# A change to a kernel

A Trainium2 kernel in Tile for eight cores. Each change is traced through the code before it is run; then its result is given, and at the end why.

## The inputs

From the reference program:

~~~python
D_MODEL = 1024
BATCH = 1
SEQ = 1024
DEPTH = 1
RWKV_HEADS = 8
RWKV_HEAD_DIM = 64
RWKV_WIDTH = RWKV_HEADS * RWKV_HEAD_DIM
DECAY_LORA = 64
AAA_LORA = 64
GATE_LORA = 160
RWKV_SIZES = (RWKV_WIDTH, RWKV_WIDTH, RWKV_WIDTH, DECAY_LORA, AAA_LORA, GATE_LORA)
RWKV_COLS = sum(RWKV_SIZES)
RWKV_GN_EPS = 64e-5
LRU_WIDTH = 512
LRU_BLOCKS = 8
LRU_BLOCK_DIM = LRU_WIDTH // LRU_BLOCKS
CONV_WIDTH = 4
LRU_C = 8.0
ATTN_HEAD_DIM = 64
DILATION_PAIRS = ((128, 1), (512, 4), (2048, 16))
N_GROUPS = len(DILATION_PAIRS)
HEADS_PER_GROUP = 4
ATTN_HEADS = N_GROUPS * HEADS_PER_GROUP
ATTN_WIDTH = ATTN_HEADS * ATTN_HEAD_DIM
ATTN_OUT_WIDTH = HEADS_PER_GROUP * ATTN_HEAD_DIM
BLK = 128
N_BUCKETS = 32
MAX_DISTANCE = 2048
NEG_INF = -1e30
N_BRANCHES = 3
D_FF = 4 * D_MODEL
RMS_EPS = 1e-6
IN_SIZES = (RWKV_COLS, LRU_WIDTH, LRU_WIDTH, ATTN_WIDTH, ATTN_WIDTH, ATTN_WIDTH, N_BRANCHES * D_MODEL)
D_IN = sum(IN_SIZES)
kernel_name = 'hybrid_rwkv7_rglru_dilated_attn_block'
~~~

The reference program's inputs, by name, type and shape, before any split over the cores:

~~~text
x: bfloat16 [1, 1024, 1024]
rel_bias: bfloat16 [32, 12]
norm_mix_g: bfloat16 [1, 1024]
w_in: bfloat16 [1, 1024, 8224]
rwkv_mu: bfloat16 [1, 1824]
rwkv_w0: bfloat16 [1, 512]
rwkv_w_up: bfloat16 [1, 64, 512]
rwkv_a0: bfloat16 [1, 512]
rwkv_a_up: bfloat16 [1, 64, 512]
rwkv_g_up: bfloat16 [1, 160, 512]
rwkv_k_k: bfloat16 [1, 512]
rwkv_k_a: bfloat16 [1, 512]
rwkv_r_k: bfloat16 [1, 8, 64]
rwkv_ln_g: bfloat16 [1, 512]
rwkv_ln_b: bfloat16 [1, 512]
proj_a: bfloat16 [1, 512, 1024]
conv_w: bfloat16 [1, 4, 512]
conv_b: bfloat16 [1, 512]
lru_wa: bfloat16 [1, 8, 64, 64]
lru_ba: bfloat16 [1, 512]
lru_wx: bfloat16 [1, 8, 64, 64]
lru_bx: bfloat16 [1, 512]
lru_lambda: bfloat16 [1, 512]
proj_b: bfloat16 [1, 512, 1024]
q_norm_g: bfloat16 [1, 64]
k_norm_g: bfloat16 [1, 64]
proj_c: bfloat16 [1, 256, 1024]
w_out: bfloat16 [1, 1024, 1024]
norm_mlp_g: bfloat16 [1, 1024]
mlp_up: bfloat16 [1, 1024, 4096]
mlp_down: bfloat16 [1, 4096, 1024]
~~~

## The kernel

This version passes the check below. Parts that the changes do not touch are left out, as marked.

~~~python
import math
import ml_dtypes
import numpy as np
import concourse.bass as bass
from concourse import mybir
BF = mybir.dt.bfloat16
F32 = mybir.dt.float32
AF = mybir.ActivationFunctionType
OP = mybir.AluOpType
GROUPS = [list(range(8))]
KAP = math.exp(-0.5)
NP_BF = ml_dtypes.bfloat16
CORES = ("core_a", "core_b", "hbm")
L0, L1 = 1152, 384
LT_ALL = L0 + 2 * L1
def input_shard_spec():
    row = (None, CORES)
    return {
        "rwkv_k_k": row,
        "rwkv_k_a": row,
        "rwkv_r_k": (None, CORES, None),
        "rwkv_ln_g": row,
# ... lines 23 to 31 left out
def _t5(dist):
    d = np.maximum(dist, 0)
    large = 16 + (
        np.log(np.maximum(d, 1).astype(np.float32) / np.float32(16))
        / np.float32(math.log(2048 / 16))
        * np.float32(16)
    ).astype(np.int32)
    large = np.minimum(large, 31)
    return np.where(d < 16, d, large)
# ... lines 41 to 67 left out
def kernel(tc, ins, outs):
    nc = tc.nc
    out = outs[0][0]
    V, S, P, T = nc.vector, nc.scalar, nc.gpsimd, nc.tensor
# ... lines 72 to 91 left out
    def sb(shape, dt, name, tag=None, bufs=None):
        kw = {}
        if tag:
            kw["tag"] = tag
        if bufs:
            kw["bufs"] = bufs
        return pool.tile(shape, dt, name=name, **kw)
    def pg(name, dt=F32, n=512):
        return pp.tile([128, n], dt, name=name, tag="g", bufs=4)
    def pf(name, dt=F32, n=512):
        return pp.tile([128, n], dt, name=name, tag="f", bufs=2)
    def pw_(name, dt=F32, n=512):
        return pp.tile([128, n], dt, name=name, tag="w", bufs=2)
    def mm(o, lhsT, rhs, start=True, stop=True, skip=False):
        return T.matmul(o, lhsT=lhsT, rhs=rhs, start=start, stop=stop, skip_group_check=skip)
    def after(b, a, dep=None):
        tc.add_manual_dep(b.ins, a.ins.name, dep or order_dep, reason="order")
    wslot = lambda name, dt=BF, n=4096: wp.tile([128, n], dt, name=name, tag="w", bufs=10)
# ... lines 110 to 118 left out
    wlru = slot_c[:, 1024:2048].rearrange("p (i k c) -> p i k c", i=2, k=8)
    lora = slot_c[:, 2048:4096].rearrange("p (i c) -> p i c", i=4)
    wup, aup, gup1, gup2 = lora[0:65, 0], lora[0:65, 1], lora[:, 2], lora[0:32, 3]
# ... lines 122 to 140 left out
    prow2b = sb([13, 64], BF, "prow2b")
    wm = sb([128, 512], BF, "wm", tag="sq")
    V.memset(wm[:], 0.0)
    apid = nc.scalar.partition_id()
# ... lines 145 to 163 left out
    def cblk(i):
        return cb[:, i * 128 : (i + 1) * 128]
    ident = cblk(0)
    m_3 = cb[:, 128:512].rearrange("p (a t) -> p a t", a=3)
    m_lvl = {d: cblk(4 + i) for i, d in enumerate((1, 2, 4, 8, 16, 32, 64))}
    bd1, bdm, flip, cent, m_1t = (cblk(i) for i in range(11, 16))
    hT = sb([128, 8, 128], BF, "hT", tag="Reff")
    hp = sb([128, 8], BF, "hp")
    ss = sb([128, 4], F32, "ss")
    scr = sb([128, 1024], BF, "scr", tag="Tb", bufs=3)
    sq_act = S.activation(scr[:, 0:512], xs[:, 0:512], AF.Square, accum_out=ss[:, 0:1])
    for a_, b_ in ((slice(0, 3), mu3), (slice(3, 4), ins["rwkv_k_k"][:, :]), (slice(4, 5), ins["rwkv_k_a"][:, :])):
        after(lda(out=prow2[a_, :], in_=b_), sq_act)
    V.tensor_tensor_reduce(
        out=scr[:, 512:1024], in0=xs[:, 512:1024], in1=xs[:, 512:1024], scale=1.0, scalar=0.0,
        op0=OP.mult, op1=OP.add, accum_out=ss[:, 2:3],
    )
# ... lines 181 to 183 left out
    V.scalar_tensor_tensor(out=ms[:, 0:1], in0=ss[:, 2:3], scalar=1.0 / 1024, in1=ms[:, 0:1], op0=OP.mult, op1=OP.add)
# ... lines 185 to 197 left out
    for q in range(2):
        pt = pg("pt_x")
        for j in range(4):
            for e in range(2):
# ... lines 202 to 205 left out
        if q == 0:
# ... lines 207 to 209 left out
            )
        else:
            for j in range(4):
                ev_act = S.activation(hT[:, 4 + j, :], pt[:, j * 128 : (j + 1) * 128], AF.Copy, scale=par[:, 4 + j : 5 + j])
    epsr = sb([128, 1], F32, "epsr")
    epsg = sb([128, 1], F32, "epsg")
# ... lines 216 to 226 left out
    sp8 = sb([128, 8], F32, "sp8")
    S.activation(sp8[:], par[:, 8:16], AF.Square, accum_out=ss[:, 1:2])
    ps_p = pf("ps_p")
    after(mm(ps_p[:, 0:1], ones_f[:], ss[:, 1:2]), x_mm)
# ... lines 231 to 235 left out
    V.scalar_tensor_tensor(out=hp[:], in0=par[:, 8:16], scalar=rsp[:], in1=par[:, 0:8], op0=OP.mult, op1=OP.mult)
# ... lines 237 to 239 left out
        with tc.collective(replica_groups=GROUPS, stream="gx%d" % q, shared_outs=[ev], sems=1) as cc:
# ... lines 241 to 245 left out
    def cload(out, in_, eng=None):
        d = (eng or nc.sync).dma_start(out=out, in_=in_)
        tc.add_manual_dep(d.ins, chain[-3].ins.name, sync_dep, reason="throttle")
        chain.append(d)
    cload(wr[:, 0], in_=w_in_k[:, :, bass.ds(pid * 64, 64)])
    cload(gup1, in_=ins["rwkv_g_up"][0, 0:128, :])
    cload(gup2, in_=ins["rwkv_g_up"][0, 128:160, :])
    cload(wr[:, 2], in_=w_in_k[:, :, bass.ds(pid * 64 + 1024, 64)])
    def warm(n, src, behind):
        ps = pw_("ps_warm")
        for i in range(n):
            after(mm(ps[:], src[:, 0:128], src[:, 0:512], skip=True), behind)
    one_mu = sb([128, 6], F32, "one_mu")
    V.tensor_scalar(one_mu[:, 3:6], par[:, 16:19], -1.0, 1.0, op0=OP.mult, op1=OP.add)
    g1act = sb([128, 128], BF, "g1act")
    g2act = sb([32, 128], BF, "g2act")
    snd1 = sb([64, 8, 2, 128], BF, "snd1", tag="th")
    sndg = sb([64, 8, 128], BF, "sndg", tag="lf")
    rcv1 = slot_i[0:64, 0:2048].rearrange("p (q r t) -> p q r t", q=2, r=8)
    rcvg = slot_i[0:64, 2048:3072].rearrange("p (r t) -> p r t", r=8)
    tanh_last = [None]
    def lora_in(i, c0, m):
        zl = pg("zl")
        for k in range(8):
            mm(zl[0:m, 1:129], wl[:, k, c0 : c0 + m], hT[:, k, :], start=(k == 0), stop=(k == 7), skip=True)
        for k in range(8):
            mm(zl[0:m, 0:1], wl[:, k, c0 : c0 + m], hp[:, k : k + 1], start=False, stop=(k == 7), skip=True)
        t1 = sb([128, 128], F32, "lt1", tag="lt1", bufs=2)
        S.activation(t1[0:m, :], zl[0:m, 1:129], AF.Copy, scale=one_mu[0:m, 3 + i : 4 + i])
        f = sb([128, 128], F32, "lfx", tag="lfx", bufs=2)
        if i == 0:
            V.scalar_tensor_tensor(
                out=f[0:64], in0=zl[0:64, 0:128], scalar=par[0:64, 16:17], in1=t1[0:64], op0=OP.mult, op1=OP.add
            )
            V.scalar_tensor_tensor(
                out=aact[0:64, :], in0=zl[64:128, 0:128], scalar=par[64:128, 16:17], in1=t1[64:128], op0=OP.mult, op1=OP.add
            )
            S.activation(wact[0:64, :], f[0:64], AF.Tanh)
        else:
            V.scalar_tensor_tensor(
                out=f[0:m], in0=zl[0:m, 0:128], scalar=par[0:m, 16 + i : 17 + i], in1=t1[0:m], op0=OP.mult, op1=OP.add
            )
            tanh_last[0] = S.activation(f[0:m], f[0:m], AF.Tanh, scale=0.5)
            dst = g1act if i == 1 else g2act
            V.tensor_scalar(dst[:], f[0:m], 0.5, 0.5, op0=OP.mult, op1=OP.add)
    def lora_up(qi):
        pu = pg("pu")
        for h2 in range(4):
            o = pu[:, h2 * 128 : (h2 + 1) * 128]
            cs = slice(h2 * 128, (h2 + 1) * 128)
            if qi == 0:
                mm(o, wup[:, cs], wact[:])
            elif qi == 1:
                mm(o, aup[:, cs], aact[:])
            else:
                after(mm(o, gup1[:, cs], g1act[:], stop=False), z_last)
                mm(o, gup2[:, cs], g2act[:], start=False)
        if qi < 2:
            tu = sb([128, 512], F32, "tu", tag="f4", bufs=4)
            tu_act = S.activation(tu[:], pu[:], AF.Tanh, scale=0.5)
            for e in range(2):
                o_ = V.tensor_scalar(
                    snd1[:, e::2, qi, :],
                    tu[64 * e : 64 * e + 64, :].rearrange("p (h t) -> p h t", h=4),
                    0.5, 0.5, op0=OP.mult, op1=OP.add,
                )
            return o_
        for e in range(2):
            a_ = S.activation(
                sndg[:, e::2, :], pu[64 * e : 64 * e + 64, :].rearrange("p (h t) -> p h t", h=4), AF.Copy,
            )
        return a_
    lora_in(0, 0, 128)
    lora_up(0)
    snd1_op = lora_up(1)
    with tc.collective(replica_groups=GROUPS, stream="lo", shared_outs=[rcv1], sems=1) as cc:
        inc = cc.remote_dma_broadcast_einops(
            rcv1, snd1[:], remote_sem=cc.sems[0], rearrange="R p S q f -> S p q R f"
        )
        cc.wait_inc(cc.sems[0], inc, acquire=[rcv1])
    chain[:] = [snd1_op] * 3
    for row, n, src in (
        (0, 1, ins["rwkv_r_k"][0]), (1, 1, ins["rwkv_ln_g"][:, :]), (2, 1, ins["rwkv_ln_b"][:, :]),
        (3, 4, ins["conv_w"][0]), (7, 1, ins["conv_b"][:, :]), (8, 1, ins["lru_ba"][:, :]), (9, 1, ins["lru_bx"][:, :]),
        (10, 1, ins["lru_lambda"][:, :]), (11, 1, ins["q_norm_g"][:, :]), (12, 1, ins["k_norm_g"][:, :]),
    ):
        after(ldp(out=prow2b[row : row + n, :], in_=src), snd1_op)
    cload(cb[:, 128:], in_=c_cb[:, 128:])
    for i in range(2):
        cload(wlru[:, i], in_=w_in_k[:, :, bass.ds(pid * 64 + 1824 + i * 512, 64)])
    for i, (kind, g) in enumerate([(0, 0), (0, 1), (0, 2), (1, 1), (1, 2), (2, 1), (2, 2), (1, 0), (2, 0)]):
        cload(
            watt[:, :, i * 64 : (i + 1) * 64] if i < 7 else watt0[:, :, (i - 7) * 64 : (i - 6) * 64],
            w_in_k[:, :, bass.ds(hg * 64 + (2848 + 768 * kind + 256 * g), 64)],
        )
    cload(ohs, in_=c_oh[bass.ds(pid % 2, 1), :, :].rearrange("o b l -> (o b) l"))
    cload(
        tabl[0:32, :].unsqueeze(2),
        ins["rel_bias"][:, :].rearrange("b (g h) -> b g h", g=3)[:, :, bass.ds(hg, 1)],
    )
    for s in range(2):
        r = slice(64 * s, 64 * s + 64)
        cload(wa_bd[r, r], ins["lru_wa"][0, 0])
        cload(wx_bd[r, r], ins["lru_wx"][0, 0])
    for b in range(3):
        cload(wg[:, b], w_in_k[:, :, bass.ds(pid * 128 + 5152 + 1024 * b, 128)])
    cload(prow3[:], in_=ins["norm_mlp_g"].rearrange("o (k p) -> (o k) p", p=128))
    cload(idf[:], in_=c_id[:, :])
    lora_in(1, 128, 128)
    lora_in(2, 256, 32)
    t2_last = [None]
    def t2_mm(w, name, ps_of=None):
        ps = (ps_of or pg)(name)
        for k in range(8):
            for s in range(2):
                t2_last[0] = mm(
                    ps[64 * s : 64 * s + 64, :],
                    w[:, k, :], every[:, k, 4 * s : 4 * s + 4, :].rearrange("p r t -> p (r t)"), start=(k == 0), stop=(k == 7),
                )
        return ps
    lo, hi = slice(0, 64), slice(64, 128)
    lerp_act = {}
    z_rkv = {i: None for i in range(3)}
    def lerp(i):
        ps = z_rkv[i]
        t1 = sb([128, 512], F32, "t1", tag="f4", bufs=4)
        lerp_act[i] = S.activation(t1[:], ps[:], AF.Copy, scale=one_mu[:, i : i + 1])
        f = sb([128, 512], BF, "rkv%d" % i)
        ops = [
            V.scalar_tensor_tensor(
                out=f[:, 1:512], in0=ps[:, 0:511], scalar=pc(i), in1=t1[:, 1:512], op0=OP.mult, op1=OP.add
            ),
            V.tensor_copy(f[lo, 0:1], t1[lo, 0:1]),
            V.scalar_tensor_tensor(
                out=f[hi, 0:1], in0=ps[lo, 511:512], scalar=pc(i, lo), in1=t1[hi, 0:1], op0=OP.mult, op1=OP.add
            ),
        ]
        if i != 1:
            late(*ops)
        return f
    def late(*ops):
        for o in ops:
            after(o, bt_op)
    ps_p2 = pf("ps_p2")
    for e in range(2):
        mm(ps_p2[64 * e : 64 * e + 64, 0:5], prow2[:], ident[0:5, 0:5])
    pa2 = sb([128, 18], F32, "pa2")
    V.tensor_copy(pa2[:, 0:5], ps_p2[:, 0:5])
    def pc(i, r=slice(0, 128)):
        return pa2[r, i : i + 1]
    V.tensor_scalar(one_mu[:, 0:3], pa2[:, 0:3], -1.0, 1.0, op0=OP.mult, op1=OP.add)
    z_rkv[1] = t2_mm(wr[:, 1], "z_rkv", pg)
    z_rkv[0] = t2_mm(wr[:, 0], "z_rkv", pf)
    z_rkv[2] = t2_mm(wr[:, 2], "z_rkv", pf)
    z_last = t2_last[0]
    snd1_act = lora_up(2)
    with tc.collective(replica_groups=GROUPS, stream="lg", shared_outs=[rcvg], sems=1) as cc:
        inc = cc.remote_dma_broadcast_einops(
            rcvg, sndg[:], remote_sem=cc.sems[0], rearrange="R p S f -> S p R f"
        )
        cc.wait_inc(cc.sems[0], inc, acquire=[rcvg])
    f_k = lerp(1)
    sq = sb([128, 512], BF, "sq", tag="sq")
    S.activation(sq[:], f_k[:], AF.Square, scale=pc(3))
    ps_ss = pg("ps_ss")
    mm(ps_ss[:], bd1, sq[:])
    lag = sb([128, 3, 512], BF, "lag")
    def lag_copy(qi):
        src = rcvg if qi == 2 else rcv1[:, qi]
        for s in range(2):
            o_ = V.tensor_copy(
                lag[64 * s : 64 * s + 64, qi].rearrange("p (r t) -> p r t", r=4), src[:, 4 * s : 4 * s + 4, :]
            )
            if qi == 2:
                late(o_)
    lag_copy(0)
    lam, aa, gg = lag[:, 0, :], lag[:, 1, :], lag[:, 2, :]
    Gc = sb([128, 512], F32, "Gc", tag="f4", bufs=4)
    V.tensor_tensor_scan(
        out=Gc[:], data0=rmask[:].rearrange("p a b -> p (a b)"), data1=lam, initial=0.0, op0=OP.mult, op1=OP.add
    )
    G4 = Gc[:].rearrange("p (q t) -> p q t", q=4)
    X = sb([128, 512], F32, "X", tag="f4", bufs=4)
    V.scalar_tensor_tensor(
        out=X[:].rearrange("p (q t) -> p q t", q=4), in0=G4[:, :, 127:128].to_broadcast([128, 4, 128]),
        scalar=-0.5, in1=G4, op0=OP.mult, op1=OP.add,
    )
    X3 = sb([128, 512], F32, "X3", tag="f4", bufs=4)
    V.tensor_sub(X3[:], X[:], lam)
    e1 = sb([128, 512], BF, "e1", tag="e1")
    e2 = sb([128, 512], BF, "e2", tag="e2")
    e3 = sb([128, 512], BF, "e3", tag="e3")
    set6 = S.preload_act_table_set("natural_log_exp_and_others")
    after(set6, tanh_last[0])
    e_acts = [
        S.activation(e3[:], X3[:], AF.Exp, scale=-KAP),
        S.activation(e2[:], X[:], AF.Exp, scale=KAP),
    ]
    for e in e_acts:
        after(e, set6)
    def wload(src, a, b, name, m=4, t=None):
        t = wslot(name)[:] if t is None else t
        v = t[:, 0 : a * b].rearrange("p (a b) -> p a b", a=a)
        m = min(m, a)
        for i in range(m):
            cload(v[:, i * a // m : (i + 1) * a // m], src[:, i * a // m : (i + 1) * a // m])
        return v
    ssc = sb([128, 512], F32, "ssc", tag="ssc")
    V.tensor_scalar_max(ssc[:], ps_ss[:], 1e-24)
    inv = ssc
    a6 = S.activation(inv[:], ssc[:], AF.Ln, scale=float(2**17))
    kk_act = S.activation(inv[:], inv[:], AF.Exp, scale=-0.5, bias=lnc[:])
    e_acts.append(S.activation(e1[:], X[:], AF.Exp, scale=-KAP))
    after(e_acts[-1], kk_act)
    kkn = sb([128, 512], BF, "kkn", tag="kkn")
    V.scalar_tensor_tensor(out=kkn[:], in0=f_k[:], scalar=pc(3), in1=inv[:], op0=OP.mult, op1=OP.mult)
    AR = sb([128, 4, 2, 128], BF, "AR")
    def q4(t):
        return t.rearrange("p (q t) -> p q t", q=4)
    V.scalar_tensor_tensor(
        out=AR[:, :, 0, :], in0=q4(kkn[:]), scalar=-1.0, in1=q4(e3[:]), op0=OP.mult, op1=OP.mult
    )
    bk = sb([128, 512], BF, "bk", tag="bk")
    lag_copy(1)
    V.tensor_mul(bk[:], kkn[:], aa)
    Bt = sb([128, 512], BF, "Bt")
    bt_op = V.tensor_mul(Bt[:], bk[:], e2[:])
    LT = slot_h[:, 0 : 1024].rearrange("p (a b) -> p a b", a=8)
    Mb = slot_h[:, 1024 : 2048].rearrange("p (a b) -> p a b", a=8)
    MTb = slot_h[:, 2048 : 3072].rearrange("p (a b) -> p a b", a=8)
    idr = ident.unsqueeze(1).to_broadcast([128, 4, 128])
    def c4(t):
        return t.rearrange("p (c t) -> p c t", c=4)
    Tb = sb([128, 8, 128], BF, "Tb", tag="Tb", bufs=3)
    TbT = sb([128, 8, 128], BF, "TbT", tag="Tb", bufs=3)
    for h in range(2):
        hs = slice(64 * h, 64 * h + 64)
        cs = slice(4 * h, 4 * h + 4)
        pl = pg("ps_L")
        for q in range(4):
            mm(pl[:, q * 128 : (q + 1) * 128], AR[hs, q, 0, :], Bt[hs, q * 128 : (q + 1) * 128])
        V.tensor_tensor(out=Tb[:, cs, :], in0=c4(pl[:]), in1=m_lvl[1].unsqueeze(1).to_broadcast([128, 4, 128]), op=OP.mult)
        pl = pg("ps_LT")
        for q in range(4):
            lvl_mm = mm(pl[:, q * 128 : (q + 1) * 128], Bt[hs, q * 128 : (q + 1) * 128], AR[hs, q, 0, :])
        lt_act = S.activation(LT[:, cs, :], c4(pl[:]), AF.Copy)
        V.tensor_tensor(out=TbT[:, cs, :], in0=c4(pl[:]), in1=m_1t.unsqueeze(1).to_broadcast([128, 4, 128]), op=OP.mult)
        V.tensor_tensor(out=Mb[:, cs], in0=Tb[:, cs, :], in1=idr, op=OP.add)
        V.tensor_tensor(out=MTb[:, cs], in0=TbT[:, cs, :], in1=idr, op=OP.add)
    AX = slot_h[:, 3072 : 4096].rearrange("p (a b) -> p a b", a=8)
    Btok = slot_i[:, 3072 : 3584].rearrange("p (a b) -> p a b", a=8)
    Ktok = slot_i[:, 3584 : 4096].rearrange("p (a b) -> p a b", a=8)
    Vtok = slot_j[:, 0 : 512].rearrange("p (a b) -> p a b", a=8)
    def tok_copies():
        for src, dst in ((f_v, Vtok), (None, AX), (Bt, Btok), (Kt, Ktok)):
            pt = pg("pt_tok", BF)
            for q in range(4):
                i_ = AR[:, q, 0, :] if src is None else src[:, q * 128 : (q + 1) * 128]
                T.transpose(pt[:, q * 128 : (q + 1) * 128], i_, ident)
            o = (AX[:, :, 0:64] if dst is AX else dst[:]).rearrange("p (s q) j -> p q s j", s=2)
            S.activation(o, pt[:].rearrange("p (q s j) -> p q s j", q=4, s=2), AF.Copy)
    RT = slot_i[:, 0 : 3072].rearrange("p (a c b) -> p a c b", a=8, c=3)
    def masked_a(c):
        s, q = c // 4, c % 4
        hs = slice(64 * s, 64 * s + 64)
        pa = pg("ps_A")
        mm(pa[:, 0:128], Bt[hs, q * 128 : (q + 1) * 128], AR[hs, q, 1, :])
        mm(pa[:, 128:384], Kt[hs, q * 128 : (q + 1) * 128], AR[hs, q, :, :])
        V.tensor_tensor(
            out=RT[:, c], in0=pa[:, 0:384].rearrange("p (a t) -> p a t", a=3), in1=m_3, op=OP.mult
        )
    def par_cols(t, d, e):
        return t.rearrange("p (n e d) -> p n e d", e=2, d=d)[:, :, e, :]
    def par_cols4(t, d, e):
        return t.rearrange("p c (n e d) -> p c n e d", e=2, d=d)[:, :, :, e, :]
    tbs = {}
    def level_t(d, h):
        nb = 64 // d
        if h == 0:
            tbs[d] = sb([128, 8, 128], BF, "Tb", tag="Tb", bufs=3)
            P.memset(tbs[d][:], 0.0)
        pt = pg("ps_T")
        for c in range(4):
            mm(
# ... lines 530 to 533 left out
        if nb == 1:
# ... lines 535 to 537 left out
            )
        else:
            o = V.tensor_tensor(
                out=par_cols4(tbs[d][:, hs, :], d, 0), in0=pt[:, 0:256].rearrange("p (c n d) -> p c n d", c=4, d=d),
# ... lines 542 to 544 left out
    def level_m(d, h):
        hs = slice(4 * h, 4 * h + 4)
        tb = tbs[d]
        ps = pg("ps_M")
        def cv(a, c):
            return ps[:, a + c * 64 : a + (c + 1) * 64].rearrange("p (n d) -> p n d", d=d)
        def hv(a):
            return ps[:, a : a + 256].rearrange("p (c n d) -> p c n d", c=4, d=d)
        mm(hv(256), ident, par_cols4(MTb[:, hs], d, 1), skip=True)
        if d < 64:
            mm(hv(0), ident, par_cols4(Mb[:, hs], d, 0), start=False, skip=True)
            for c in range(4):
                g = 4 * h + c
                mm(cv(0, c), MTb[:, g, :], par_cols(tb[:, g, :], d, 0), start=False, skip=True)
        for c in range(4):
            g = 4 * h + c
            last = mm(cv(256, c), tb[:, g, :], par_cols(MTb[:, g, :], d, 1), start=False, skip=True)
        act = None
        if d < 64:
            act = S.activation(par_cols4(Mb[:, hs], d, 0), hv(0), AF.Copy)
        if h == 0:
            S.activation(par_cols4(MTb[:, hs], d, 1), hv(256), AF.Copy)
        else:
            V.tensor_copy(par_cols4(MTb[:, hs], d, 1), hv(256))
        return last, act
    level_t(2, 0)
# ... lines 571 to 574 left out
    level_t(4, 1)
    f_r = lerp(0)
    f_v = lerp(2)
    one_ka = sb([128, 1], F32, "one_ka")
    o_ = V.tensor_scalar(one_ka[:], pc(4), -1.0, 1.0, op0=OP.mult, op1=OP.add)
    km = sb([128, 512], BF, "km")
    late(o_, V.tensor_scalar(km[:], aa, pc(4), one_ka[:], op0=OP.mult, op1=OP.add))
    V.tensor_mul(km[:], km[:], f_k[:])
    Kt = sb([128, 512], BF, "Kt")
    V.tensor_mul(Kt[:], km[:], e2[:])
    V.tensor_mul(AR[:, :, 1, :], q4(f_r[:]), q4(e1[:]))
    lag_copy(2)
    em = sb([128, 4], F32, "em")
    em_act = S.activation(em[:].unsqueeze(2), G4[:, :, 127:128], AF.Exp, scale=-0.5 * KAP)
    after(em_act, kk_act)
    em64 = sb([64, 8], F32, "em64")
    late(V.tensor_copy(em64[:, 0:4], em[lo, :]), V.tensor_copy(em64[:, 4:8], em[hi, :]))
# ... lines 592 to 594 left out
    for e in range(2):
        after(mm(ps_p2b[64 * e : 64 * e + 64, 0:13], prow2b[:], ident[0:13, 0:13]), lvl_mm)
    V.tensor_copy(pa2[:, 5:18], ps_p2b[:, 0:13])
    hb = sb([128, 2], F32, "hb")
    V.tensor_scalar_mul(hb[:], pa2[:, 13:15], 0.5)
    c1 = sb([128, 4], F32, "c1")
    V.scalar_tensor_tensor(out=c1[:, 0:1], in0=pc(15), scalar=-1.0, in1=pc(15), op0=OP.mult, op1=OP.max)
    after(S.activation(c1[:, 0:1], c1[:, 0:1], AF.Exp, scale=-1.0), lt_act)
    one_t = ones_f[:, 0:1]
    sp_act = S.activation(c1[:, 0:1], c1[:, 0:1], AF.Ln, bias=one_t)
    V.tensor_scalar(c1[:, 1:2], pc(15), -1.0, 0.0, op0=OP.mult, op1=OP.max)
    V.tensor_add(c1[:, 2:3], c1[:, 0:1], c1[:, 1:2])
    V.tensor_scalar_mul(c1[:, 3:4], c1[:, 2:3], 4.0)
    V.tensor_scalar_mul(c1[:, 2:3], c1[:, 2:3], -4.0)
    nc1, pc1 = c1[:, 2:3], c1[:, 3:4]
    set11 = S.preload_act_table_set("gelu_apprx_tanh_and_others")
    for e in e_acts + [em_act, kk_act, sp_act]:
        after(set11, e)
    tanhs = []
    def tanh_act(*a, **kw):
        d = S.activation(*a, **kw)
        after(d, set11)
        tanhs.append(d)
    xc, tha, thx, tn = (slot_g[:, 512 * i : 512 * (i + 1)] for i in range(4))
    gy = sb([128, 512], BF, "gy")
    psx = pw_("z_xb")
    def lru_z(w, ps):
        res = []
        for k in range(8):
            for s in range(2):
                res.append(mm(
                    ps[64 * s : 64 * s + 64, :], w[:, k, :],
                    every[:, k, 4 * s : 4 * s + 4, :].rearrange("p r t -> p (r t)"), start=(k == 0), stop=(k == 7),
                ))
        return res
    for m_ in lru_z(wlru[:, 0], psx):
        after(m_, z_last)
    S.activation(zx[:, 3:515], psx[:], AF.Copy)
    late(V.tensor_copy(zx[hi, 0:3], psx[lo, 509:512]))
    for i in range(4):
        pfb = pw_("ps_f")
        after(mm(pfb[0:3, 0:480], tabl[:], ohs[:, i * 480 : (i + 1) * 480]), lvl2_mm)
        after(S.activation(fb[:, i * 480 : (i + 1) * 480], pfb[0:3, 0:480], AF.Copy), lvl2_act)
    scr_b = nc.dram_tensor("scr_bias", [3, LT_ALL], BF)
    nc.sync.dma_start(out=scr_b[:, :], in_=fb)
    B0 = sb([128, 2, 640], BF, "B0")
    B12 = sb([128, 2, 256], BF, "B12")
    sap = scr_b[:, :]
    for r in range(2):
        nc.sync.dma_start(out=B0[:, r], in_=bass.AP(tensor=sap.tensor, offset=2 - 2 * r, ap=[[4, 128], [1, 640]]))
        nc.sync.dma_start(
            out=B12[:, r],
            in_=bass.AP(tensor=sap.tensor, offset=(1 + r) * LT_ALL + L0 + r * L1, ap=[[1, 128], [1, 256]]),
        )
    psy = pw_("z_yb")
    yb_mms = lru_z(wlru[:, 1], psy)
    gy_act = S.activation(gy[:], psy[:], AF.Copy)
    xcb = sb([128, 512], BF, "xcb")
    conv_ops = [V.tensor_scalar(xc[:], zx[:, 0:512], pc(8), pc(12), op0=OP.mult, op1=OP.add)]
    for i in range(1, 4):
        o = xcb[:] if i == 3 else xc[:]
        conv_ops.append(
            V.scalar_tensor_tensor(out=o, in0=zx[:, i : i + 512], scalar=pc(8 + i), in1=xc[:], op0=OP.mult, op1=OP.add)
        )
    pga = pw_("ps_ga")
    ga_mm = mm(pga[:], wa_bd[:], xcb[:])
    tanh_act(tha[:], pga[:], AF.Tanh, scale=0.5, bias=hb[:, 0:1])
    pgx = pw_("ps_gx")
    gx_mm = mm(pgx[:], wx_bd[:], xcb[:])
    tanh_act(thx[:], pgx[:], AF.Tanh, scale=0.5, bias=hb[:, 1:2])
    tanh_act(tn[:], tha[:], AF.Tanh, scale=pc1, bias=pc1)
    tanh_act(gy[:], gy[:], AF.Gelu_apprx_tanh)
    set6b = S.preload_act_table_set("natural_log_exp_and_others")
# ... lines 668 to 685 left out
    last, act = level_m(64, 1)
    for m_ in yb_mms:
        after(m_, last)
    px = pg("ps_x2")
    for c in range(8):
        mm(px[:, c * 64 : (c + 1) * 64], RT[:, c, 1, :], Vtok[:, c, :])
    S.activation(AX[:, :, 64:128], px[:].rearrange("p (c j) -> p c j", c=8), AF.Copy)
    for m_ in (ga_mm, gx_mm):
        after(m_, last)
    WZ = slot_j[:, 512 : 1536].rearrange("p (a b) -> p a b", a=8)
    for h in range(2):
        hs = slice(4 * h, 4 * h + 4)
        pw = pg("ps_wz")
        for c in range(4):
            mm(pw[:, c * 128 : (c + 1) * 128], MTb[:, 4 * h + c, :], AX[:, 4 * h + c, :])
        if h == 0:
            S.activation(WZ[:, hs], pw[:].rearrange("p (c t) -> p c t", c=4), AF.Copy)
        else:
            V.tensor_copy(WZ[:, hs], pw[:].rearrange("p (c t) -> p c t", c=4))
    rk = km
    V.tensor_mul(rk[:], f_r[:], km[:])
    rkw = sb([128, 128], BF, "rkw")
    V.tensor_scalar_mul(rkw[:], bd1, pc(5))
    pb = pg("ps_b")
    mm(pb[:], rkw[:], rk[:])
    bv = sb([128, 512], BF, "bv", tag="sq")
    V.tensor_mul(bv[:], pb[:], f_v[:])
    gA = sb([128, 512], BF, "gA", tag="e1")
    V.tensor_scalar_mul(gA[:], gg, pc(6))
    gB = sb([128, 512], BF, "gB", tag="e2")
    V.scalar_tensor_tensor(out=gB[:], in0=bv[:], scalar=pc(7), in1=gg, op0=OP.add, op1=OP.mult)
    PT = slot_j[0:64, 3072 : 3584].rearrange("p (a b) -> p a b", a=8)
    pP = pg("ps_P")
    for c in range(8):
        o = pP[0:64, c * 64 : (c + 1) * 64]
        mm(o, ident[:, 0:64], ident[:, 0:64], start=True, stop=False)
        mm(o, WZ[:, c, 0:64], Btok[:, c, :], start=False)
    pt_act = S.activation(PT, pP[0:64, :].rearrange("p (c j) -> p c j", c=8), AF.Copy)
    pQ = pg("ps_Q")
    for c in range(8):
        o = pQ[0:64, c * 64 : (c + 1) * 64]
        mm(o, Btok[:, c, :], WZ[:, c, 64:128], start=(c == 0), stop=False, skip=True)
        mm(o, Ktok[:, c, :], Vtok[:, c, :], start=False, stop=True, skip=True)
    after(set11, pt_act)
    Reff = slot_j[:, 1536 : 2560].rearrange("p (a b) -> p a b", a=8)
# ... lines 731 to 733 left out
    for h in range(2):
        pr = pg("ps_R")
        for c in range(4):
            o = pr[0:64, c * 128 : (c + 1) * 128]
            mm(o, ident[:, 64 * h : 64 * h + 64], AR[:, c, 1, :], start=True, stop=False)
            mm(o, WZ[:, 4 * h + c, 0:64], RT[:, 4 * h + c, 0, :], start=False)
        V.tensor_copy(Reff[lo, 4 * h : 4 * h + 4, :], pr[0:64, :].rearrange("p (c t) -> p c t", c=4))
    pY = pg("ps_Y")
    for c in range(8):
        s, q = c // 4, c % 4
        o = pY[64 * s : 64 * s + 64, q * 128 : (q + 1) * 128]
        mm(o, WZ[:, c, 64:128], RT[:, c, 0, :], start=(q == 0), stop=False, skip=True)
        mm(o, Vtok[:, c, :], RT[:, c, 2, :], start=False, stop=(c == 0), skip=True)
    for c in range(7):
        o = pQ[0:64, c * 64 : (c + 1) * 64]
        if c > 0:
            mm(o, PT[:, c, :], Tst[lo, c, :], start=False, stop=True, skip=True)
        V.tensor_scalar_mul(Tst[lo, c + 1, :], o, sig[:, c : c + 1])
        s, q = (c + 1) // 4, (c + 1) % 4
        mm(
            pY[64 * s : 64 * s + 64, q * 128 : (q + 1) * 128], Tst[:, c + 1, :], Reff[:, c + 1, :],
            start=False, stop=True, skip=True,
        )
    ysb = sb([128, 512], BF, "ysb", tag="e3")
    ysb_act = S.activation(ysb[:], pY[:], AF.Copy)
    pyc = pg("ps_yc")
    mm(pyc[:], cent, ysb[:])
    ysq = sb([128, 512], BF, "ysq", tag="kkn")
    ysq_act = S.activation(ysq[:], pyc[:], AF.Square)
    pvr = pg("ps_vr")
    mm(pvr[:], bdm, ysq[:])
    rstd = sb([128, 512], F32, "rstd", tag="f4", bufs=4)
    gn_act = S.activation(rstd[:], pvr[:], AF.Ln, bias=epsg[:])
    rstb = sb([128, 512], BF, "rstb", tag="bk")
    after(gn_act, set6b)
    gn_act2 = S.activation(rstb[:], rstd[:], AF.Exp, scale=-0.5)
    snda = sb([128, 512], BF, "snda", tag="e3")
    V.tensor_mul(snda[:], pyc[:], rstb[:])
    V.tensor_mul(snda[:], snda[:], gA[:])
# ... lines 773 to 781 left out
    def a2a(dst, src, stream):
        with tc.collective(replica_groups=GROUPS, stream=stream, shared_outs=[dst], sems=1) as cc:
            inc = cc.remote_dma_broadcast_einops(
                dst, src, remote_sem=cc.sems[0], rearrange="R p S f -> S p R f"
            )
            cc.wait_inc(cc.sems[0], inc, acquire=[dst])
# ... lines 788 to 792 left out
    V.scalar_tensor_tensor(out=m2[:], in0=la2[:], scalar=1.0, in1=tn[:], op0=OP.add, op1=OP.mult)
# ... lines 794 to 820 left out
    rq = sb([128, 28], F32, "rq")
    def rms(c0, c1_):
        v = rq[:, c0:c1_]
        l_ = S.activation(v, ssq[:, c0:c1_], AF.Ln, scale=1.0 / 64, bias=epsr[:])
        return l_, S.activation(v, v, AF.Exp, scale=-0.5)
# ... lines 826 to 859 left out
    V.scalar_tensor_tensor(out=gqk[:], in0=pc(16), scalar=0.125, in1=pc(17), op0=OP.mult, op1=OP.mult)
    QT = slot_e[0:64, 0:1536].rearrange("p (a b c) -> p a b c", a=3, b=4)
    KT = slot_e[0:64, 1536:2560].rearrange("p (a b c) -> p a b c", a=2, b=4)
    K0T = slot_e[0:64, 2560:3584]
    def tr4(c0, w, perm):
        pt = pf("pt_a")
        for ti in range(4):
            mm(pt[0:w, ti * 128 : (ti + 1) * 128], zn[:, ti, c0 : c0 + w], perm)
        return pt
# ... lines 869 to 876 left out
    pt = pp.tile([128, 1024], BF, name="pt_a0", tag="f", bufs=2)
# ... lines 878 to 885 left out
    def att_dims(ti):
        n = ti % 2
        n0 = 640 if n else 512
        n1 = 256 if n else 128
        return ti // 2, n, n0, n1, n0 + 2 * n1, (512 * n - 128 if n else 0), ti // 2 * 2
    def att_logits(ti, ring):
        rp, n, n0, n1, tot, k0, kt0 = att_dims(ti)
        lg = lg2[:, ti % 2]
# ... lines 894 to 923 left out
        V.tensor_reduce(out=nm[:], in_=mx[:, 0 : ng + 1], axis=mybir.AxisListType.X, op=OP.max)
# ... lines 925 to 937 left out
    def att_pv(ti, dg, ring):
# ... lines 939 to 942 left out
        for b0 in range(0, nb, 4):
# ... lines 944 to 949 left out
            else:
                S.activation(pT[:, b0 : b0 + bn].rearrange("p a b -> p (a b)"), pp_t[:, 0 : bn * 128], AF.Copy)
        pT_mms.append(pt_mm)
        vals = [V0[:, k0 // 128 + j, :] for j in range(n0 // 128)]
        for g in range(2):
            vals += [V12[:, kt0 + j, g, :] for j in range(n + 1)]
        pO = ring("ps_O")
        for b in range(nb):
            m_ = mm(pO[0:64, 0:128], vals[b], pT[:, b, :], start=(b == 0), stop=(b == nb - 1))
        V.tensor_copy(
            sndc8[:, 4 * n : 4 * n + 4, :].rearrange("p s f -> p (s f)").rearrange("p (q r) -> p q r", r=2)[:, :, rp],
            pO[0:64, 0:128],
        )
        return m_
    th = sb([128, 3, 1024], BF, "th", tag="th")
    gT = sb([128, 3, 8, 128], BF, "gT")
    def gate(b):
        for hf in range(2):
            pz = pw_("ps_g")
            for k in range(8):
                m_ = mm(
                    pz[:], wg[:, b, k, :], every[:, k, 4 * hf : 4 * hf + 4, :].rearrange("p r t -> p (r t)"),
                    start=(k == 0), stop=(k == 7),
                )
                after(m_, lvl_mm if b == 1 else (a0_mm, lg_mms[1])[hf] if b == 0 else (att_0, att_1)[hf])
            v = th[:, b, hf * 512 : (hf + 1) * 512]
            if b < 2:
                S.activation(v, pz[:], AF.Copy)
            else:
                after(S.activation(v, pz[:], AF.Tanh, scale=0.5), att_set)
        if b < 2:
            after(S.activation(th[:, b, :], th[:, b, :], AF.Tanh, scale=0.5), att_set)
        a2a(gT[:, b], th[:, b, :].rearrange("p (s f) -> p s f", s=8), "g%d" % b)
        return m_
    gate(1)
    dgs = [att_logits(0, pg), att_logits(1, pg)]
    gate(0)
    V.scalar_tensor_tensor(out=thx[:], in0=thx[:], scalar=1.0, in1=xcb[:], op0=OP.add, op1=OP.mult)
    lru_b = V.scalar_tensor_tensor(out=thx[:], in0=thx[:], scalar=0.5, in1=m2[:], op0=OP.mult, op1=OP.mult)
    V.tensor_tensor_scan(out=hh[lo], data0=la[lo], data1=thx[lo], initial=0.0, op0=OP.mult, op1=OP.add)
    hin = sb([128, 1], F32, "hin")
    V.tensor_copy(hin[hi], hh[lo, 511:512])
    V.tensor_tensor_scan(out=hh[hi], data0=la[hi], data1=thx[hi], initial=hin[hi], op0=OP.mult, op1=OP.add)
# ... lines 993 to 998 left out
    att_0 = att_pv(0, dgs[0], pf)
    dgs.append(att_logits(2, pg))
    att_1 = att_pv(1, dgs[1], pf)
    dgs.append(att_logits(3, pg))
    att_2 = att_pv(2, dgs[2], pf)
    gate(2)
# ... lines 1005 to 1007 left out
    def pload(nm, n):
        return wload(ins[nm][0].rearrange("(k p) c -> p k c", p=128), n, 1024, "w_" + nm)
# ... lines 1010 to 1012 left out
    def load_up(i, m, t=None):
        return wload(up[:, :, 512 * i : 512 * (i + 1)], 8, 512, "wu", m, t)
    wu = [load_up(i, 4) for i in range(4)]
    wu.append(load_up(4, 4, sb([128, 4096], BF, "wu_big", tag="big")[:]))
    wev = sb([128, 8192], BF, "wu_every", tag="every")
    wu += [load_up(5 + i, 4 - 2 * i, wev[:, 4096 * i : 4096 * (i + 1)]) for i in range(2)]
    wu.append(load_up(7, 2))
    dn = ins["mlp_down"][0].rearrange("(k p) c -> p k c", p=128)
    pieces = [(256 * i, 256) for i in range(4)]
    wd = []
    for c0, w in pieces:
        kk_ = 4096 // w
        wd.append([wload(dn[:, i * kk_ : (i + 1) * kk_, c0 : c0 + w], kk_, w, "wd", 2) for i in range(32 // kk_)])
    mT = sb([128, 8, 128], BF, "mT", tag="zk0")
    macc = [sb([128, 4, 128], BF, "macc%d" % q, tag="f4", bufs=4) for q in range(2)]
    n_in = [0, 0]
    def proj(b, q, w, src, n_k, ps_of):
        ps = ps_of("ps_y%d%d" % (b, q))
        for R in range(4):
            c0 = (4 * q + R) * 128
            for k in range(n_k):
                m_ = mm(ps[:, R * 128 : (R + 1) * 128], w[:, k, c0 : c0 + 128], src(k), start=(k == 0), stop=(k == n_k - 1))
                after(m_, p_last[-1])
        rs_ = slice(4 * q, 4 * q + 4)
        n_in[q] += 1
        o = macc[q][:] if n_in[q] == 1 else sb([128, 4, 128], BF, "mc", tag="zn", bufs=1)[:]
        V.scalar_tensor_tensor(out=o, in0=gT[:, b, rs_, :], scalar=1.0, in1=c4(ps[:]), op0=OP.add, op1=OP.mult)
        if n_in[q] > 1:
            V.tensor_add(macc[q][:] if n_in[q] == 2 else mT[:, rs_, :], macc[q][:], o)
        p_last.append(m_)
    src_a = lambda k: rcva[:, 2 * k, :]
    src_b = lambda k: rcvb[:, 2 * k, :]
# ... lines 1045 to 1058 left out
    proj(0, 1, pja, src_a, 4, pw_)
    po = [pg("ps_o%d" % n) for n in range(2)]
    ps_p3 = pp.tile([128, 64], BF, name="ps_p3", tag="f", bufs=2)
    after(T.transpose(ps_p3[:, 0:8], prow3[:], ident[0:8, 0:8]), lvl_mm)
    V.tensor_copy(par[:, 20:28], ps_p3[:, 0:8])
    x2 = sb([128, 1024], F32, "x2", tag="zq")
# ... lines 1065 to 1072 left out
    for n in range(2):
        ns = slice(n * 512, (n + 1) * 512)
        V.scalar_tensor_tensor(out=x2[:, ns], in0=po[n][:], scalar=0.5, in1=xs[:, ns], op0=OP.mult, op1=OP.add)
        pt = pg("pt_u")
        for j in range(4):
            T.transpose(pt[:, j * 128 : (j + 1) * 128], x2[:, (4 * n + j) * 128 : (4 * n + j + 1) * 128], idf[:])
        V.tensor_tensor(
            out=uT[:, 4 * n : 4 * n + 4, :], in0=pt[:].rearrange("p (k t) -> p k t", k=4),
            in1=par[:, 20 + 4 * n : 24 + 4 * n].unsqueeze(2).to_broadcast([128, 4, 128]), op=OP.mult,
        )
    for n in range(2):
        scr = sb([128, 512], BF, "scr2", tag="Tb", bufs=3)
        S.activation(scr[:], x2[:, n * 512 : (n + 1) * 512], AF.Square, accum_out=s2[:, n : n + 1])
    V.tensor_add(s2[:, 2:3], s2[:, 0:1], s2[:, 1:2])
    V.tensor_scalar(s2[:, 2:3], s2[:, 2:3], 1.0 / 1024, 1e-6, op0=OP.mult, op1=OP.add)
    V.reciprocal(s2[:, 3:4], s2[:, 2:3])
    hid = sb([128, 32, 128], BF, "hid", tag="gyb")
    for i in range(8):
        pu = pg("ps_u")
        for j in range(4):
            for k in range(8):
                mm(
                    pu[:, j * 128 : (j + 1) * 128], wu[i][:, k, j * 128 : (j + 1) * 128], uT[:, k, :],
                    start=(k == 0), stop=(k == 7),
                )
        rl = sb([128, 512], BF, "rl", tag=("kkn", "bk")[i % 2])
        S.activation(rl[:], pu[:], AF.Relu)
        V.tensor_mul(hid[:, 4 * i : 4 * i + 4].rearrange("p a b -> p (a b)"), rl[:], rl[:])
    fin_a, fin_b = wslot("fin_a"), wslot("fin_b")
    for pi, (c0, w) in enumerate(pieces):
        ps = pg("ps_d%d" % pi)
        kk_ = 4096 // w
        for k in range(32):
            mm(ps[:, 0:w], hid[:, k, :], wd[pi][k // kk_][:, k % kk_, :], start=(k == 0), stop=(k == 31))
        xo = sb([128, 512], BF, "xo", tag=("e1", "e2", "e3", "sq")[pi])
        V.scalar_tensor_tensor(
            out=xo[:, 0:w], in0=ps[:, 0:w], scalar=s2[:, 3:4], in1=x2[:, c0 : c0 + w], op0=OP.mult, op1=OP.add
        )
        fin = (fin_a, fin_b)[pi // 2][:, 2048 * (pi % 2) : 2048 * (pi % 2 + 1)].rearrange("p (r f) -> p r f", r=8)
        with tc.collective(replica_groups=GROUPS, stream="fin", shared_outs=[fin], sems=1) as cc:
            inc = cc.remote_dma_broadcast_einops(
                fin, xo[:, 0:w], remote_sem=cc.sems[0], repeat="R p f -> S p R f"
            )
            cc.wait_inc(cc.sems[0], inc, acquire=[fin])
        nc.sync.dma_start(out=out[:, c0 : c0 + w].rearrange("(r p) c -> p r c", p=128), in_=fin)
    es.close()
~~~

## The check

Each version is built for the chip and then run in the instruction-level simulator with its race detector on. The run must end, and the outputs must be finite and agree with the reference within bounds. A version can fail by a data race, a semaphore race, a deadlock, NaN or inf, wrong values, a read of memory that it has not written, or a refusal by the build. The simulator fills memory that was never written with NaN and refuses most reads of bytes that still belong to an earlier tile. Tile gives a tile its slot at its first write; tiles of one tag take their slots in the order in which the code first writes them, while other ready work may be reordered; a deadlock over slots is found when the kernel is built.

## Change 1, to the kernel above

~~~diff
--- before.py
+++ after.py
@@ -288,6 +288,7 @@
             tanh_last[0] = S.activation(f[0:m], f[0:m], AF.Tanh, scale=0.5)
             dst = g1act if i == 1 else g2act
             V.tensor_scalar(dst[:], f[0:m], 0.5, 0.5, op0=OP.mult, op1=OP.add)
+    g_ops, sg_ops = [], []
     def lora_up(qi):
         pu = pg("pu")
         for h2 in range(4):
@@ -298,7 +299,7 @@
             elif qi == 1:
                 mm(o, aup[:, cs], aact[:])
             else:
-                after(mm(o, gup1[:, cs], g1act[:], stop=False), z_last)
+                g_ops.append(mm(o, gup1[:, cs], g1act[:], stop=False))
                 mm(o, gup2[:, cs], g2act[:], start=False)
         if qi < 2:
             tu = sb([128, 512], F32, "tu", tag="f4", bufs=4)
@@ -314,6 +315,7 @@
             a_ = S.activation(
                 sndg[:, e::2, :], pu[64 * e : 64 * e + 64, :].rearrange("p (h t) -> p h t", h=4), AF.Copy,
             )
+            sg_ops.append(a_)
         return a_
     lora_in(0, 0, 128)
     lora_up(0)
@@ -358,18 +360,20 @@
         ps = (ps_of or pg)(name)
         for k in range(8):
             for s in range(2):
-                t2_last[0] = mm(
+                t2_last.append(mm(
                     ps[64 * s : 64 * s + 64, :],
                     w[:, k, :], every[:, k, 4 * s : 4 * s + 4, :].rearrange("p r t -> p (r t)"), start=(k == 0), stop=(k == 7),
-                )
+                ))
         return ps
     lo, hi = slice(0, 64), slice(64, 128)
-    lerp_act = {}
+    lerp_act, lerp_op = {}, {}
     z_rkv = {i: None for i in range(3)}
     def lerp(i):
         ps = z_rkv[i]
         t1 = sb([128, 512], F32, "t1", tag="f4", bufs=4)
         lerp_act[i] = S.activation(t1[:], ps[:], AF.Copy, scale=one_mu[:, i : i + 1])
+        if i != 1:
+            after(lerp_act[i], kk_act)
         f = sb([128, 512], BF, "rkv%d" % i)
         ops = [
             V.scalar_tensor_tensor(
@@ -380,12 +384,13 @@
                 out=f[hi, 0:1], in0=ps[lo, 511:512], scalar=pc(i, lo), in1=t1[hi, 0:1], op0=OP.mult, op1=OP.add
             ),
         ]
+        lerp_op[i] = ops[0]
         if i != 1:
             late(*ops)
         return f
     def late(*ops):
         for o in ops:
-            after(o, bt_op)
+            after(o, mt_op)
     ps_p2 = pf("ps_p2")
     for e in range(2):
         mm(ps_p2[64 * e : 64 * e + 64, 0:5], prow2[:], ident[0:5, 0:5])
@@ -397,18 +402,23 @@
     z_rkv[1] = t2_mm(wr[:, 1], "z_rkv", pg)
     z_rkv[0] = t2_mm(wr[:, 0], "z_rkv", pf)
     z_rkv[2] = t2_mm(wr[:, 2], "z_rkv", pf)
-    z_last = t2_last[0]
-    snd1_act = lora_up(2)
-    with tc.collective(replica_groups=GROUPS, stream="lg", shared_outs=[rcvg], sems=1) as cc:
-        inc = cc.remote_dma_broadcast_einops(
-            rcvg, sndg[:], remote_sem=cc.sems[0], rearrange="R p S f -> S p R f"
-        )
-        cc.wait_inc(cc.sems[0], inc, acquire=[rcvg])
+    z_last = t2_last[-1]
+    z2_mms = t2_last[-16:]
     f_k = lerp(1)
     sq = sb([128, 512], BF, "sq", tag="sq")
     S.activation(sq[:], f_k[:], AF.Square, scale=pc(3))
     ps_ss = pg("ps_ss")
-    mm(ps_ss[:], bd1, sq[:])
+    ss_mm = mm(ps_ss[:], bd1, sq[:])
+    for m_ in z2_mms[8:]:
+        after(m_, ss_mm)
+    snd1_act = lora_up(2)
+    for m_ in g_ops:
+        after(m_, z_last)
+    with tc.collective(replica_groups=GROUPS, stream="lg", shared_outs=[rcvg], sems=1) as cc:
+        inc = cc.remote_dma_broadcast_einops(
+            rcvg, sndg[:], remote_sem=cc.sems[0], rearrange="R p S f -> S p R f"
+        )
+        cc.wait_inc(cc.sems[0], inc, acquire=[rcvg])
     lag = sb([128, 3, 512], BF, "lag")
     def lag_copy(qi):
         src = rcvg if qi == 2 else rcv1[:, qi]
@@ -421,9 +431,10 @@
     lag_copy(0)
     lam, aa, gg = lag[:, 0, :], lag[:, 1, :], lag[:, 2, :]
     Gc = sb([128, 512], F32, "Gc", tag="f4", bufs=4)
-    V.tensor_tensor_scan(
+    gc_op = V.tensor_tensor_scan(
         out=Gc[:], data0=rmask[:].rearrange("p a b -> p (a b)"), data1=lam, initial=0.0, op0=OP.mult, op1=OP.add
     )
+    after(gc_op, lerp_op[1])
     G4 = Gc[:].rearrange("p (q t) -> p q t", q=4)
     X = sb([128, 512], F32, "X", tag="f4", bufs=4)
     V.scalar_tensor_tensor(
@@ -455,6 +466,8 @@
     inv = ssc
     a6 = S.activation(inv[:], ssc[:], AF.Ln, scale=float(2**17))
     kk_act = S.activation(inv[:], inv[:], AF.Exp, scale=-0.5, bias=lnc[:])
+    for a_ in sg_ops:
+        after(a_, kk_act)
     e_acts.append(S.activation(e1[:], X[:], AF.Exp, scale=-KAP))
     after(e_acts[-1], kk_act)
     kkn = sb([128, 512], BF, "kkn", tag="kkn")
@@ -491,7 +504,7 @@
         lt_act = S.activation(LT[:, cs, :], c4(pl[:]), AF.Copy)
         V.tensor_tensor(out=TbT[:, cs, :], in0=c4(pl[:]), in1=m_1t.unsqueeze(1).to_broadcast([128, 4, 128]), op=OP.mult)
         V.tensor_tensor(out=Mb[:, cs], in0=Tb[:, cs, :], in1=idr, op=OP.add)
-        V.tensor_tensor(out=MTb[:, cs], in0=TbT[:, cs, :], in1=idr, op=OP.add)
+        mt_op = V.tensor_tensor(out=MTb[:, cs], in0=TbT[:, cs, :], in1=idr, op=OP.add)
     AX = slot_h[:, 3072 : 4096].rearrange("p (a b) -> p a b", a=8)
     Btok = slot_i[:, 3072 : 3584].rearrange("p (a b) -> p a b", a=8)
     Ktok = slot_i[:, 3584 : 4096].rearrange("p (a b) -> p a b", a=8)
@@ -627,8 +640,8 @@
                     every[:, k, 4 * s : 4 * s + 4, :].rearrange("p r t -> p (r t)"), start=(k == 0), stop=(k == 7),
                 ))
         return res
-    for m_ in lru_z(wlru[:, 0], psx):
-        after(m_, z_last)
+    for i, m_ in enumerate(lru_z(wlru[:, 0], psx)):
+        after(m_, z_last if i < 8 else lvl_mm)
     S.activation(zx[:, 3:515], psx[:], AF.Copy)
     late(V.tensor_copy(zx[hi, 0:3], psx[lo, 509:512]))
     for i in range(4):
@@ -1099,16 +1112,16 @@
         S.activation(rl[:], pu[:], AF.Relu)
         V.tensor_mul(hid[:, 4 * i : 4 * i + 4].rearrange("p a b -> p (a b)"), rl[:], rl[:])
     fin_a, fin_b = wslot("fin_a"), wslot("fin_b")
-    for pi, (c0, w) in enumerate(pieces):
-        ps = pg("ps_d%d" % pi)
-        kk_ = 4096 // w
+    for oi, (pi, c0, w) in enumerate([(0, 0, 256), (1, 256, 256), (2, 512, 256), (3, 768, 128), (3, 896, 128)]):
+        ps = pg("ps_d%d" % oi)
+        kk_, wo_ = 16, c0 % 256
         for k in range(32):
-            mm(ps[:, 0:w], hid[:, k, :], wd[pi][k // kk_][:, k % kk_, :], start=(k == 0), stop=(k == 31))
-        xo = sb([128, 512], BF, "xo", tag=("e1", "e2", "e3", "sq")[pi])
+            mm(ps[:, 0:w], hid[:, k, :], wd[pi][k // kk_][:, k % kk_, wo_ : wo_ + w], start=(k == 0), stop=(k == 31))
+        xo = sb([128, 512], BF, "xo", tag=("e1", "e2", "e3", "sq", "xcb")[oi])
         V.scalar_tensor_tensor(
             out=xo[:, 0:w], in0=ps[:, 0:w], scalar=s2[:, 3:4], in1=x2[:, c0 : c0 + w], op0=OP.mult, op1=OP.add
         )
-        fin = (fin_a, fin_b)[pi // 2][:, 2048 * (pi % 2) : 2048 * (pi % 2 + 1)].rearrange("p (r f) -> p r f", r=8)
+        fin = (fin_a, fin_b)[pi // 2][:, 8 * (c0 % 512) : 8 * (c0 % 512 + w)].rearrange("p (r f) -> p r f", r=8)
         with tc.collective(replica_groups=GROUPS, stream="fin", shared_outs=[fin], sems=1) as cc:
             inc = cc.remote_dma_broadcast_einops(
                 fin, xo[:, 0:w], remote_sem=cc.sems[0], repeat="R p f -> S p R f"
~~~

### Trace

1. Hunks in order.
 - `g_ops, sg_ops`: two lists. `lora_up(2)` stores its four `gup1` matmuls (tile `pu`, PSUM tag "g") and its two `sndg` activations.
 - `t2_mm`: `t2_last` now grows instead of holding one entry.
 - `lerp(0)` and `lerp(2)`: the activation into `t1` (tag "f4") goes behind `kk_act`. `lerp_op` records the first Vector op.
 - `late`: anchor changes from `bt_op` to `mt_op`.
 - `z_last = t2_last[-1]` and `z2_mms = t2_last[-16:]`. The second half of `z2_mms` goes behind `ss_mm`. `lora_up(2)` and collective "lg" move below `ps_ss`.
 - `gc_op` goes behind `lerp_op[1]`, and `sg_ops` behind `kk_act`.
 - `mt_op` names the `MTb` add.
 - The last 8 of the 16 `psx` matmuls go behind `lvl_mm`.
 - Final loop: five pieces instead of four, `xo` tag "xcb" for the fifth, new `fin` and `wd` slices, one more collective.

2. Names. `lerp` reads `kk_act` only for `i != 1`. `lerp(1)` runs before `kk_act = S.activation(...)`, while `lerp(0)` and `lerp(2)` run after it. The first `late` calls come from `lerp(0)`, after the h loop has set `mt_op`. `lag_copy(0)` and `lag_copy(1)` skip `late`. `mt_op` ends as the h=1 add. No printed name is read unbound. Any use of `t2_last[0]` or `snd1_act` in the left-out lines cannot be judged.

3. Indices of `z2_mms`. The list starts with `None`; the calls for z1, z0 and z2 add 16 each, giving 49 entries. `t2_last[-16:]` is exactly z2: entries 0 to 7 are k=0..3 with s=0,1, and 8 to 15 are k=4..7. `z_last` is k=7, s=1 of z2, the same instruction as before.

4. Does holding z2 at k=4 damage its accumulation? Its `start=(k == 0)` matmuls have already run, one for partitions 0-63 and one for 64-127, which are separate quadrants. `ss_mm` starts a group in `ps_ss`, another PSUM tile. The Trainium skill's PSUM page limits a first-matmul clear to the bank and quadrants written, and the two live tiles are in different banks. The z2 bits remain set, so k=4..7 add. Values hold.

5. Is there a cycle through `ss_mm`? It needs `sq`, then `f_k`, whose `lerp(1)` reads z1, `pa2` and `one_mu`. z1 is complete before z2, and `pa2` comes from `ps_p2`. None of these needs z2's second half. The order of first writes on tag "g" is now zl1, zl2, z1, `ps_ss`, `pu`(2), `ps_L`, `ps_LT`. The first write of `pu`(2) waits on `z_last`, which waits on `ss_mm`, and `ps_ss` precedes `pu`(2) on the tag. Had `lora_up(2)` stayed above `ps_ss`, tag order would have demanded `pu`(2) before `ps_ss` and closed a cycle; the move avoids it.

6. "g" slots, four of them: z1, `ps_ss`, `pu`(2), `ps_L`(h=0). `ps_LT`(h=0) needs one free; z1 is released by `lerp(1)`. `ps_L`(h=1) can take the one released by `V.tensor_scalar_max(ssc[:], ps_ss[:], 1e-24)`. If `ps_LT`(h=1) takes the `pu`(2) slot, that waits for `sg_ops`, hence `kk_act`, whose input is `ssc` from `ps_ss`. The `Bt` operand of every `ps_L` already needs `kk_act` through `kkn`. There is no backward edge.

7. "f" slots, two: `ps_p2` is released by the `pa2` copy. z0 and z2 then hold both until their lerps, whose Vector ops now wait on `mt_op`. `mt_op` needs `ps_LT`, `TbT` and `ident`: a "g" tile, a "Tb" tile and a constant. No "f" tile that waits for those lerps stands on that path. The allocation behind `ps_p2b` is left out; its use follows the lerps and needs `lvl_mm`, which needs no lerp of z0 or z2.

8. "f4" slots, four: tu, tu, `t1`(1), `Gc`, then `X`, `X3`, `t1`(0), `t1`(2). `Gc` lives until `em_act`, which follows `kk_act`. `X` is read last by e1, which depends on `kk_act` and `X`. `X3` is free after e3, and `t1`(1) after `lerp(1)`. `t1`(0) and `t1`(2) can take those two. `gc_op` behind `lerp_op[1]` agrees with tag order, since `t1`(1) is written before `Gc`.

9. Does any late op precede `mt_op` in data? The late ops produce `f_r`, `f_v`, `one_ka`, `km`, `lag[:, 2]`, `em64` and the `zx` head. `mt_op`'s chain uses `f_k`, `lag` 0 and 1, `kkn`, `AR[..0..]` and `Bt`. The sets are disjoint. `psx` keeps its "w" slot until its late copy, but no level-1 matmul uses "w".

10. `psx` split: k=0..3 follow `z_last` and k=4..7 follow `lvl_mm`. The later `ps_f` and `psy` are other tiles. `lvl_mm` does not read `zx`. Accumulation again stays in its own bank. The new edges join instructions of one engine (T to T, V to V, S to S), so none of them stands in for a missing cross-engine wait; data edges remain tracked.

11. `pu`(2) groups: each slice runs `gup1` with start, then `gup2` with start=False. `g_ops` has four entries, held behind `z_last` as before. `gup2` follows `gup1` through the bytes it adds to. A later slice's start clears bits of finished slices only, in code order, and the new code alters nothing there. Copy activations may run under any table set, since the ScalarE page puts copy in every set; moving them past `kk_act` is harmless.

12. Moved collective: `sndg` is written by both `sg_ops` before the send, and `rcvg` is slot_i columns 2048-3071, disjoint from `rcv1` (0-2047). `lag_copy(2)` still comes after the wait with `acquire=[rcvg]`. `RT` overlaps `rcvg`, but `masked_a` needs `Kt`, which is created before the `lag_copy(2)` line; are its writes issued before that read? The calls are in left-out lines, after the function definitions; the diff moves neither the read line nor those calls, and both touch the one tile `slot_i`, so access tracking orders them.

13. Final pieces. `wd[3]` has two tiles of 16x256; k=0 uses [0][0], k=15 [0][15], k=16 [1][0], k=31 [1][15]. `wo_` is 0 for 768 and 128 for 896, so slices are 0:128 and 128:256. `fin` ranges are a 0:2048 and 2048:4096, then b 0:2048, 2048:3072 and 3072:4096. Each has 8w columns and rearranges to r=8, f=w. They are disjoint and cover `out` columns 0 to 1023 once.

14. Fifth `xo`: tag "xcb", 1024 bytes per partition. If the untagged tile takes its name as tag, it shares `xcb`'s slot, whose readers (`ga_mm`, `gx_mm`, `thx`) end long before. Otherwise it adds 1 KiB; the total cannot be formed. The fifth `ps_d` takes a "g" slot released by an earlier `xo` op. A 256-byte run is below the DMA page's 512-byte line-rate size, which states a read-modify-write cost; the neighbouring rows belong to separate 256-byte spans. Each collective asks for its own `sems=1`; the wait takes that collective's `inc`. Reuse of a semaphore by stream "fin" is managed out of sight, and already four sends share the stream name.

15. Forecast: no fault follows from the printed lines. The riskiest new edge is z2's second half behind `ss_mm`; it is closed by `snd1_act = lora_up(2)` standing after `ss_mm`, keeping "g" order acyclic. Residual risk lies in hidden warm-up edges, the fifth "fin" collective and the new tag.

Verdict before the run: it passes the check (chance of passing: 86 in 100).

### Result

The version passed the check.

## Why change 1 passed

A near version deadlocked:

~~~text
concourse.bass_interp.DeadlockException: Deadlock detected!
Core 0, ins I-427, InstMatmult from kernel.py::106 deadlocked waiting for instruction I-460, InstMatmult from kernel.py::106 to start in instruction I-427
Core 0, ins I-428, InstMatmult from kernel.py::106 deadlocked waiting for instruction I-460, InstMatmult from kernel.py::106 to start in instruction I-428
Core 0, ins I-431, InstMatmult from kernel.py::106 deadlocked waiting for instruction I-460, InstMatmult from kernels/tile_own_1
~~~

From that version to this one:

~~~diff
--- before.py
+++ after.py
@@ -405,10 +405,4 @@
     z_last = t2_last[-1]
     z2_mms = t2_last[-16:]
-    snd1_act = lora_up(2)
-    with tc.collective(replica_groups=GROUPS, stream="lg", shared_outs=[rcvg], sems=1) as cc:
-        inc = cc.remote_dma_broadcast_einops(
-            rcvg, sndg[:], remote_sem=cc.sems[0], rearrange="R p S f -> S p R f"
-        )
-        cc.wait_inc(cc.sems[0], inc, acquire=[rcvg])
     f_k = lerp(1)
     sq = sb([128, 512], BF, "sq", tag="sq")
@@ -418,6 +412,12 @@
     for m_ in z2_mms[8:]:
         after(m_, ss_mm)
+    snd1_act = lora_up(2)
     for m_ in g_ops:
         after(m_, z_last)
+    with tc.collective(replica_groups=GROUPS, stream="lg", shared_outs=[rcvg], sems=1) as cc:
+        inc = cc.remote_dma_broadcast_einops(
+            rcvg, sndg[:], remote_sem=cc.sems[0], rearrange="R p S f -> S p R f"
+        )
+        cc.wait_inc(cc.sems[0], inc, acquire=[rcvg])
     lag = sb([128, 3, 512], BF, "lag")
     def lag_copy(qi):
~~~

The easiest break is the pair of orders on the Tensor engine. `after(m_, ss_mm)` holds the last eight matmuls of z2 behind `ss_mm`, and `after(m_, z_last)` holds the `gup1` matmuls of `lora_up(2)` behind the last of those eight. `ss_mm` first writes `ps_ss` and a `gup1` matmul first writes `pu`, both through `pg`, tag "g". The deciding rule comes from the check's text: tiles of one tag are first written in code order.

In the passing version `snd1_act = lora_up(2)` stands after `ss_mm`. The order is `ps_ss`, then z2's second half, then `pu`, so tag order and manual edges point the same way. `ss_mm` itself needs `f_k`, hence z1, which is complete before z2.

The near version has the same edges but calls `lora_up(2)` before `lerp(1)`. Tag order then wants `pu` before `ps_ss`, while `pu` waits for `z_last`, `z_last` for `ss_mm`, and `ss_mm` for its turn behind `pu`: a cycle. The message shows matmuls I-427, I-428 and I-431 waiting for matmul I-460 to start. Likely these are held z2 matmuls and I-460 is `ss_mm`; the message names no tile. Only the place of the call and its collective differs.

The trace in hindsight. The forecast was right, and for the right cause. Step 5 decided it: it derived the cycle that `lora_up(2)` above `ps_ss` would close, which the near version's run bears out. Recounted: 49 entries in `t2_last`, sixteen for z2, `fin` ranges up to 4096. Steps 2, 7 and 12 touch left-out lines. Step 11 leans on code order among the `pu` matmuls, and step 14 guesses at the tag of `xcb` and at semaphore reuse on stream "fin". The pass settles these doubts for the simulator: the hidden names, the fifth send and the space for the fifth `xo`. It settles nothing on a chip, the cost of 256-byte runs included (not run).

To carry over. When a manual edge holds one matmul group behind the first write of a pool tile, list the first writes of that tag in code order. Check that no earlier tile of the tag waits, through other manual edges, on the held group.
